# A change to a kernel

A Trainium2 kernel in raw Bass. Each change is traced through the code before it is run; then its result is given, and at the end why.

## The inputs

From the reference program:

~~~python
D_MODEL = 1024
BATCH = 1
SEQ = 1024
DEPTH = 1
DEC_BATCH = 8
DEC_SEQ = 4
PAST_LEN = 8192
PAGE_SIZE = 128
D_CONV = D_MODEL // 2
D_POOL = D_MODEL - D_CONV
D_MIX = D_CONV + D_POOL
CONV_WIDTH = 31
CONV_CTX = CONV_WIDTH - 1
CONV_HEADS = 8
POOL_WINDOWS = (2, 4, 8, 16)
N_POOL_GROUPS = len(POOL_WINDOWS)
POOL_GROUP = D_POOL // N_POOL_GROUPS
POOL_CTX = max(POOL_WINDOWS) - 1
N_MEM = 256
X_HEADS = 4
X_HEAD_DIM = D_MODEL // X_HEADS
D_FF = 4 * D_MODEL
LN_EPS = 1e-5
DN_ALPHA = (2.0 * DEPTH) ** 0.25
DN_BETA = (8.0 * DEPTH) ** -0.25
kernel_name = "hybrid_conv_pool_xattn_decoder_step"
_drawn_inputs = setup_inputs
def setup_inputs(seed: int = 0) -> dict:
    key = jax.random.key(seed)
    ks = iter(jax.random.split(key, 40))
    nrm = lambda shape, scale: jax.random.normal(next(ks), shape, jnp.float32) * scale
    d_in = 2 * D_CONV + D_POOL
    return {
        "x_prompt": nrm((BATCH, SEQ, D_MODEL), 1.0),
        "x_sample": nrm((DEC_BATCH, DEC_SEQ, D_MODEL), 1.0),
        "mem_prompt": nrm((BATCH, N_MEM, D_MODEL), 1.0),
        "cache_mem_k": nrm((DEPTH, DEC_BATCH, N_MEM, X_HEADS, X_HEAD_DIM), 1.0),
        "cache_mem_v": nrm((DEPTH, DEC_BATCH, N_MEM, X_HEADS, X_HEAD_DIM), DN_BETA),
        "state_conv": nrm((DEPTH, DEC_BATCH, CONV_CTX, D_CONV), 0.5),
        "state_pool": nrm((DEPTH, DEC_BATCH, POOL_CTX, D_POOL), 1.0),
        "w_in": nrm((DEPTH, D_MODEL, d_in), D_MODEL ** -0.5),
        "b_in": nrm((DEPTH, d_in), 0.02),
        "conv_w": nrm((DEPTH, CONV_WIDTH, D_CONV), CONV_WIDTH ** -0.5),
        "conv_b": nrm((DEPTH, D_CONV), 0.02),
        "gn_g": 1.0 + nrm((DEPTH, D_CONV), 0.02),
        "gn_b": nrm((DEPTH, D_CONV), 0.02),
        "pool_w": nrm((DEPTH, N_POOL_GROUPS, POOL_GROUP, POOL_GROUP), POOL_GROUP ** -0.5),
        "pool_scale": 1.0 + nrm((DEPTH, D_POOL), 0.1),
        "w_out": nrm((DEPTH, D_MIX, D_MODEL), D_MIX ** -0.5 * DN_BETA),
        "ln1_g": 1.0 + nrm((DEPTH, D_MODEL), 0.02),
        "ln1_b": nrm((DEPTH, D_MODEL), 0.02),
        "xq_w": nrm((DEPTH, D_MODEL, D_MODEL), D_MODEL ** -0.5),
        "xk_w": nrm((DEPTH, D_MODEL, D_MODEL), D_MODEL ** -0.5),
        "xv_w": nrm((DEPTH, D_MODEL, D_MODEL), D_MODEL ** -0.5 * DN_BETA),
        "xo_w": nrm((DEPTH, D_MODEL, D_MODEL), D_MODEL ** -0.5 * DN_BETA),
        "ln2_g": 1.0 + nrm((DEPTH, D_MODEL), 0.02),
        "ln2_b": nrm((DEPTH, D_MODEL), 0.02),
        "w1": nrm((DEPTH, D_MODEL, D_FF), D_MODEL ** -0.5),
        "b1": nrm((DEPTH, D_FF), 0.02),
        "w2": nrm((DEPTH, D_FF, D_MODEL), D_FF ** -0.5 * DN_BETA),
        "b2": nrm((DEPTH, D_MODEL), 0.02),
        "ln3_g": 1.0 + nrm((DEPTH, D_MODEL), 0.02),
        "ln3_b": nrm((DEPTH, D_MODEL), 0.02),
    }
def setup_inputs(seed=0):
    import zlib
    import numpy as np
    out = dict(_drawn_inputs(seed))
    spreads = {}
    factors = {'b_in': 2.689,
     'conv_b': 6.293,
     'gn_g': 21.4,
     'gn_b': 22.128,
     'ln1_g': 2.729,
     'ln1_b': 2.741,
     'ln2_g': 2.706,
     'ln2_b': 2.747,
     'b1': 4.62,
     'b2': 18.826,
     'ln3_g': 7.581,
     'ln3_b': 8.015,
     'pool_scale': 3.84}
    for name, (base, spread) in spreads.items():
        noise = np.random.default_rng([zlib.crc32(name.encode()), seed]).standard_normal(out[name].shape)
        drawn = base * np.exp(spread * noise) if base else spread * noise
        out[name] = __import__('jax').numpy.asarray(drawn.astype(out[name].dtype))
    for name, factor in factors.items():
        out[name] = (out[name] * factor).astype(out[name].dtype)
    return out
~~~

## The kernel

This version passes the check below. Parts that the changes do not touch are left out, as marked.

~~~python
from contextlib import ExitStack
import concourse.bass as bass
from concourse import mybir
P = 128
D = 1024
NB = D // P
TP = 1024
SB, ST = 8, 4
TS = SB * ST
T = TP + TS
D_CONV = 512
CB = D_CONV // P
PB = 4
TAPS = 31
CTX = TAPS - 1
WINDOWS = (2, 4, 8, 16)
PCTX = 15
NMEM = 256
# ... lines 19 to 21 left out
GB = FF // P // FFG
# ... lines 23 to 25 left out
CHUNKS = ((0, 384), (384, 768), (768, 1056))
# ... lines 27 to 29 left out
PIECES += [(slice(k, k + 4), *c) for c in CHUNKS[1:] for k in range(0, NB, 4)]
SLAB = NB * P
EXT = TP + CTX
DEXT = ST + CTX
# ... lines 34 to 40 stand in the diff
COLS = {}
_at = 0
for _name, _n in (("conv_w", CB * TAPS), ("b_in", 12), ("conv_b", 4), ("gn_g", 4), ("gn_b", 4), ("pool_scale", 4),
                  ("ln1_g", 8), ("ln1_b", 8), ("ln2_g", 8), ("ln2_b", 8), ("ln3_g", 8), ("ln3_b", 8),
# ... lines 45 to 50 left out
SIX = {b: 1 for b in range(6)}
LN_MEAN = {6: 2, 7: 1}
def times(n, banks):
    return {b: n * k for b, k in banks.items()}
# ... lines 55 to 62 stand in the diff
          ("T2", SIX, ())]
for _g in range(FFG):
    STAGES += [(f"W1{_g}", *LINEAR), (f"W2{_g}", *LINEAR)]
STAGES += [("C3", LN_MEAN, ()), ("T3", SIX, ())]
FREED, FILLED = {}, {}
_n, _f = {b: 0 for b in range(8)}, {b: 0 for b in range(8)}
for _name, _uses, _silent in STAGES:
    FREED[_name], FILLED[_name] = dict(_n), dict(_f)
# ... lines 71 to 73 left out
def decoder_step(nc, xT, memT, slabs, pool_w, params, consts, conv_state, pool_state, dec_kv,
# ... lines 75 to 78 left out
    AX = mybir.AxisListType.X
# ... lines 80 to 83 left out
    O_Q = O_XL + NB * T * 4
    O_W = O_Q + NB * BLK * 4
    O_KV = O_W + 6 * SLAB * 4
    O_S = O_KV + 32768
    O_PAR = O_S + 4 * T * 4
    O_CON = O_PAR + -(-NPAR // 8) * 32
    O_SMALL = O_CON + NCONST * 4
    def at(name, shape, dt, offset):
        return nc.alloc_sbuf_tensor_at(name, shape, dt, offset=offset)
# ... lines 93 to 96 left out
    qf = at("mix_full", [P, NB, BLK], f32, O_Q)
    mem = at("mem", [P, 2, NB, NMEM], f32r, O_KV + 16384)
    memf = at("mem_full", [P, 2, NB, NMEM], f32, O_KV + 16384)
    raw = at("w_raw", [P, 2, SLAB], f32, O_W)
    raw_slots = [raw[:, b, :].rearrange("p (a n) -> p a n", a=2) for b in range(2)]
    wh = at("w_high", [P, 2, SLAB], f32r, O_W + 2 * SLAB * 4)
    wl = at("w_low", [P, 2, SLAB], f32r, O_W + 4 * SLAB * 4)
    kh = at("k_high", [P, NB, NMEM], f32r, O_KV)
    kl = at("k_low", [P, NB, NMEM], f32r, O_KV + 8192)
# ... lines 106 to 112 stand in the diff
    pth = at("prob_t_high", [P, 2, 4, 2 * P], f32r, O_S + 8192)
    ptl = at("prob_t_low", [P, 2, 4, 2 * P], f32r, O_XH)
    qz = at("dec_q", [P, NB, SB, HEADS * ST], f32, O_XH + 2 * T * 4)
    dkv = at("dec_kv", [P, RING, D], f32, O_XH + 3 * T * 4)
# ... lines 117 to 123 stand in the diff
    par = at("params", [P, NPAR], f32, O_PAR)
    con = at("consts", [P, NCONST], f32, O_CON)
    small = at("small", [P, 80], f32, O_SMALL)
    ones = at("ones", [P, 1], f32, O_SMALL + 320)
    poolw = qf[:, CB - 1, BLK - PB * P:BLK]
    inv128, inv64, ident = con[:, 0:P], con[:, P:2 * P], con[:, 2 * P:3 * P]
    def col(name, i=0, n=1):
        c = COLS[name] + i
        return par[:, c:c + n] if isinstance(c, int) else par[:, bass.ds(c, n)]
    ps = [ctx.enter_context(nc.psum_tensor(f"bank{b}", [P, 512], f32)) for b in range(6)]
    conv_sum = ctx.enter_context(nc.psum_tensor("conv_sum", [P, TP], f32))
    ps += [conv_sum[:, b * 512:(b + 1) * 512] for b in range(2)]
    sems = {}
    def sem(name):
        if name not in sems:
            sems[name] = ctx.enter_context(nc.semaphore(name))
        return sems[name]
    full = [sem(f"bank_full{b}") for b in range(8)]
    free = [sem(f"bank_free{b}") for b in range(8)]
    split_done, used = sem("split_done"), sem("slab_used")
    class Own:
        def __init__(self, eng, name):
            self.eng, self.sem, self.n = eng, sem(name), 0
        def done(self, ins):
            ins.then_inc(self.sem, 1)
            self.n += 1
            return self.n
        def wait(self, n=None):
            self.eng.wait_ge(self.sem, self.n if n is None else n)
        def link(self, ins):
            self.done(ins)
            self.wait()
    def conv_dec(i):
        return qf[:, i, EXT:EXT + SB * DEXT].rearrange("p (b n) -> p b n", b=SB)
    def pool_dec(g):
        return qf[:, CB + g, PEXT:PEXT + SB * DPEXT].rearrange("p (b n) -> p b n", b=SB)
    def by_request(ap):
        return ap.rearrange("p (b n) -> p b n", b=SB)
    def over_blocks(ap, n=NB):
        return ap.unsqueeze(1).broadcast_to([P, n, ap.shape[-1]])
    def slab_arrived(eng, stage, n, p, c, i, last=2):
        b = 3 * p + c
        if c == last:
            eng.wait_ge(used, n + 1)
        else:
            eng.wait_ge(full[b], FILLED[stage][b] + i + 1)
        return b
    def halves(w, p):
        return w[:, p, :].rearrange("p (a n) -> p a n", a=2)
# ... lines 173 to 175 left out
    def _(sp):
        def load(n, p):
            sp.dma_start(raw[:, p, :], slabs[bass.ds(n, 1)].rearrange("a p n -> p (a n)")).then_inc(sem(f"raw_in{p}"), 16)
# ... lines 179 to 197 left out
        def loads(lo, hi):
            with sp.Fori(lo // 2, hi // 2) as i:
                for p in range(2):
                    sp.wait_ge(split_done, 2 * i + p - 1)
                    load(2 * i + p, p)
        loads(2, S_K)
        for n in range(S_K, S_E1):
            k = (n - S_K) % 4
            if n < S_K + 2:
                sp.wait_ge(split_done, n - 1)
# ... lines 208 to 214 stand in the diff
                sp.wait_ge(sem("dec_used"), n - RING + 1)
            sp.dma_start(dkv[:, n % RING, :], dec_kv[n]).then_inc(sem(f"dec_in{n % RING}"), 16)
        loads(S_XO + 4, NSLAB)
        for c, (a, z) in enumerate(CHUNKS):
            for h in range(2):
                sp.wait_ge(sem("x_norm"), NB * (6 + c) + 4 * (h + 1))
                f = slice(4 * h, 4 * h + 4)
                sp.dma_start(yT[:, f, a:z], xf[:, f, a:z]).then_inc(sem("y_out"), 16)
        sp.wait_ge(sem("y_out"), 96)
        sp.wait_ge(sem("k_out"), 16)
        sp.wait_ge(sem("v_out"), 16)
        for i in range(CB):
            sp.wait_ge(sem(f"conv_out{i}"), 32)
        for g in range(PB):
            sp.wait_ge(sem(f"pool_out{g}"), 32)
# ... lines 230 to 235 stand in the diff
        def split(n, p, turn, own=0):
            pool.wait_ge(sem(f"raw_in{p}"), 16 * (turn + 1 - own // 4))
            if not (isinstance(n, int) and n < 2):
                pool.wait_ge(used, n - 1)
                pool.sem_inc(sem("slot_turned"), 1)
            pool.tensor_tensor(wh[:, p, :], raw[:, p, :], one, ALU.mult).then_inc(high_done, 1)
            pool.wait_ge(high_done, n + 1 - own)
            pool.tensor_tensor(wl[:, p, :], raw[:, p, :], wh[:, p, :].bitcast(f32), ALU.subtract).then_inc(split_done, 1)
        def splits(lo, hi):
            with pool.Fori(lo // 2, hi // 2) as i:
                for p in range(2):
                    split(2 * i + p, p, i, MEM_SLABS if lo >= S_E1 else 0)
        def restore(b):
            pool.tensor_tensor(xf[:, b, :], xh[:, b, :].bitcast(f32), xl[:, b, :].bitcast(f32), ALU.add)\
                .then_inc(sem("x_restored"), 1)
        def square_sum(n, *blocks):
            scr = s3 if n == 3 else s
# ... lines 253 to 281 stand in the diff
            restore(b)
        split(31, 1, 15, MEM_SLABS)
        splits(32, 34)
        split(34, 0, 17, MEM_SLABS)
        pool.wait_ge(sem("gn_n"), CB)
        pool.memset(inv64, 1.0 / D).then_inc(sem("inv_d_set"), 1)
# ... lines 288 to 334 left out
    def _(pe):
        def take(b, n):
            if not (isinstance(n, int) and n == 0):
                pe.wait_ge(free[b], n)
# ... lines 339 to 342 left out
        def slab_chunk(stage, p, c, i, parts, a, z, ready, signal):
            b = 3 * p + c
            take(b, FREED[stage][b] + i)
            for k in range(NB):
# ... lines 347 to 349 left out
                high, low = parts(k, a, z)
                last = product(ps[b][:, 0:z - a], wh[:, p, w], wl[:, p, w], high, low, k == 0, k == NB - 1)
            last.then_inc(signal, 1)
        def slab(stage, n, p, i, parts, chunks=CHUNKS, ready=None, after=None):
# ... lines 354 to 358 left out
        def pair_by_chunks(stage, n0, ready):
            for c, (a, z) in enumerate(CHUNKS):
                for p in range(2):
                    if c == 0:
                        pe.wait_ge(split_done, n0 + p + 1)
# ... lines 364 to 368 left out
        def x_parts(k, a, z):
# ... lines 370 to 372 left out
        def pairs(stage, n0, lo, hi, parts, chunks=CHUNKS, ready=None):
            with pe.Fori(lo, hi) as i:
                for p in range(2):
                    slab(stage, n0 + 2 * i + p, p, i, parts, chunks, ready)
        def first_pair(stage, n0, parts, chunks=CHUNKS, ready=None):
            for p in range(2):
                slab(stage, n0 + p, p, 0, parts, chunks, ready if p == 0 else None)
        def x_ready(c, k):
# ... lines 381 to 389 stand in the diff
                pe.wait_ge(sem("split_half"), 2 * i + p + 1)
                take(3 * p, FREED["K"][3 * p] + i)
                for k in range(NB):
                    if k == 4:
                        pe.wait_ge(split_done, S_K + 2 * i + p + 1)
# ... lines 395 to 406 stand in the diff
                if z > TP:
                    last = pe.matmul(ps[b][:, zp - a:z - a], w, pool_dec(g)[:, :, PCTX:DPEXT], start=True, stop=True)
                last.then_inc(full[b], 1)
        for i in range(4):
            for p in range(2):
                pe.wait_ge(sem("split_half"), S_V - S_K + 2 * i + p + 1)
                for mt in range(2):
# ... lines 414 to 419 stand in the diff
                        if mt == 0 and k == 2:
                            pe.wait_ge(split_done, S_V + 2 * i + p + 1)
                        w = slice(k * 256, (k + 1) * 256)
                        last = product(ps[b][:, o:o + 256], mem[:, 0, 4 * p + k, m], mem[:, 1, 4 * p + k, m],
                                       wh[:, p, w], wl[:, p, w], p == 0 and k == 0, p == 1 and k == 3)
                    if mt == 1:
# ... lines 426 to 438 stand in the diff
                    if after and m == 1:
                        after(c)
        def gn_means(i):
            for c, (a, z) in enumerate(CHUNKS):
# ... lines 443 to 445 left out
                pe.matmul(ps[b][:, 0:z - a], inv64, qf[:, i, a:z], start=True, stop=True).then_inc(full[b], 1)
        def gn_variances(i):
# ... lines 448 to 455 left out
            if i == CB - 1:
                last.then_inc(full[6], 1)
        def gn_spread(i):
            for c, (a, z) in enumerate(CHUNKS):
                u = 3 * i + c
                b = 6 + u % 2
# ... lines 462 to 469 stand in the diff
            gn_means(i)
        half_slab("E1", S_E1 + 2, 0, 2, CB)
        for i in range(CB):
            gn_variances(i)
        half_slab("E1", S_E1 + 3, 1, 3, CB, blocks=(0,))
        pe.wait_ge(sem("gn_select"), 1)
# ... lines 476 to 479 left out
        def ln_pivot(n):
            pe.wait_ge(sem("ln_y"), n)
            for c, (a, z) in enumerate(CHUNKS):
                b = 6 + c % 2
                take(b, FREED[f"C{n}"][b] + c // 2)
                pe.matmul(ps[b][:, 0:z - a], inv128, xf[:, 0, a:z], start=True, stop=True).then_inc(full[b], 1)
        def ln_stats(n, c):
            a, z = CHUNKS[c]
            src = s3 if n == 3 else s
# ... lines 489 to 491 left out
            pe.matmul(ps[c][:, 0:z - a], inv64, src[:, 0, a:z], start=True, stop=False)
            pe.matmul(ps[c][:, 0:z - a], inv64, xf[:, NB - 1, a:z], start=False, stop=True).then_inc(full[c], 1)
            pe.wait_ge(sem("ln_sq7"), 3 * (n - 1) + c + 1)
# ... lines 495 to 502 stand in the diff
        half_slab("E2", S_E2 + 3, 1, 3, 0, after=lambda c: ln_stats(1, c - 1) if c else None)
        ln_stats(1, 2)
        def x_normed(n):
            def ready(c, k):
# ... lines 507 to 510 left out
        def scores(t):
            for h in range(HEADS):
# ... lines 513 to 516 left out
                for k in range(2):
                    f = 2 * h + k
                    tok = slice(t * P, (t + 1) * P)
# ... lines 520 to 546 left out
        pe.wait_ge(sem("kv_low"), 2)
# ... lines 548 to 641 left out
    def _(act):
        own = Own(act, "act_own")
        for i, (f, a, z) in enumerate(PIECES):
            act.wait_ge(sem(f"x_in{i}"), 16)
            act.copy(xh[:, f, a:z], xf[:, f, a:z]).then_inc(sem("x_high"), 1)
# ... lines 647 to 669 stand in the diff
                if z > TP:
                    own.done(ins)
                    ins = act.activation(pool_dec(g)[:, :, PCTX:DPEXT], by_request(ps[b][:, zp - a:z - a]),
                                         ACT.Identity, bias=col("b_in", 2 * CB + g))
# ... lines 674 to 682 stand in the diff
        def slab_high(n):
            p, k, turn = n % 2, (n - S_K) % 4, (n - S_K) // 4
            before = S_K // 2 if k < 2 else 0
            act.wait_ge(sem(f"raw_in{k}"), 16 * (before + turn + 1))
# ... lines 687 to 722 stand in the diff
        for i in range(CB):
            act.wait_ge(sem("gn_d"), 3 * (i + 1))
            act.activation(qf[:, i, T:2 * T], qf[:, i, 0:T], ACT.Square).then_inc(sem("gn_sq"), 1)
        act.wait_ge(full[6], FILLED["GV"][6] + 1)
        act.activation(s[0:GROWS, 0, 0:CHUNKS[0][1]], ps[6][0:GROWS, 0:CHUNKS[0][1]], ACT.Sqrt, bias=par[0:GROWS, COLS["eps"]:COLS["eps"] + 1])\
            .then_inc(free[6], 1)
        for i in range(CB):
# ... lines 730 to 732 left out
            act.wait_ge(sem("gn_out"), i + 1)
            act.copy(q[:, i, 0, :], qf[:, i, T:2 * T]).then_inc(sem("mix_high"), 1)
        def ln(n, scr):
# ... lines 736 to 741 stand in the diff
                if j >= 2:
                    act.wait_ge(sem("ln_sq_used"), (NB - 2) * (n - 1) + j - 1)
                act.activation(scr[:, 3 if j else 1, :], xf[:, j, :], ACT.Square).then_inc(sem("ln_sq"), 1)
# ... lines 745 to 749 left out
            def mean_square(c):
                a, z = CHUNKS[c]
                act.wait_ge(full[c], FILLED[f"T{n}"][c] + 1)
                act.activation(scr[:, 0, a:z], ps[c][:, 0:z - a], ACT.Square).then_inc(sem("ln_mean_sq"), 1)
                if n == 3:
                    act.wait_ge(full[3 + c], FILLED["T3"][3 + c] + 1)
                    act.copy(scr[:, 1, a:z], ps[c][:, 0:z - a]).then_inc(sem("ln_mean_kept"), 1)
# ... lines 757 to 760 left out
            def affine(c, half):
                a, z = CHUNKS[c]
                for j in range(4 * half, 4 * half + 5):
                    if j < 4 * half + 4:
# ... lines 765 to 768 left out
                        act.activation(xf[:, j, a:z], xf[:, j, a:z], ACT.Identity, scale=col(f"ln{n}_g", j),
                                       bias=col(f"ln{n}_b", j)).then_inc(sem("x_norm"), 1)
# ... lines 771 to 791 left out
        def prob_exp(t):
            for h in range(HEADS):
# ... lines 794 to 799 left out
                ins = act.activation(prob[:, t % 2, h * NMEM:(h + 1) * NMEM], ps[b][:, (h % 2) * NMEM:(h % 2 + 1) * NMEM],
# ... lines 801 to 864 left out
        for g in range(FFG):
            stage, n0 = f"W1{g}", S_FF + g * 2 * GB
            for i in range(GB // 2):
                for p in range(2):
                    j = 2 * i + p
                    for c, (a, z) in enumerate(CHUNKS):
                        done = 24 * g + 3 * j + c
# ... lines 872 to 880 left out
    def _(dve):
        own = Own(dve, "dve_own")
        stt, tt, ts = dve.scalar_tensor_tensor, dve.tensor_tensor, dve.tensor_scalar
        for i, (f, a, z) in enumerate(PIECES):
            dve.wait_ge(sem("x_high"), i + 1)
            tt(xl[:, f, a:z], xf[:, f, a:z], xh[:, f, a:z].bitcast(f32), ALU.subtract).then_inc(sem("x_low"), 1)
        dve.wait_ge(sem("mem_high"), 1)
        tt(mem[:, 1], memf[:, 1], mem[:, 0].bitcast(f32), ALU.subtract).then_inc(sem("mem_low"), 1)
        dve.wait_ge(sem("const_in"), 32)
        dve.wait_ge(sem("pad_done"), 2)
        def tap(i, k):
            u, w = qf[:, i, k:k + TP], col("conv_w", TAPS * i + k)
            if k == 0:
                dve.wait_ge(sem("u_done"), 2 * (i + 1))
                return ts(conv_sum[:], u, w, col("conv_b", i), ALU.mult, ALU.add)
            out = qf[:, i, 0:TP] if k == TAPS - 1 else conv_sum[:]
            return stt(out, u, w, conv_sum[:], ALU.mult, ALU.add)
# ... lines 898 to 910 stand in the diff
            if hi == TAPS:
# ... lines 912 to 953 stand in the diff
            for c, (a, z) in enumerate(CHUNKS):
                b = 3 * m + c
                if b == 5:
                    dve.wait_ge(used, S_E1 + turn + 1)
                else:
                    dve.wait_ge(full[b], FILLED["E1"][b] + turn + 1)
# ... lines 960 to 967 stand in the diff
                b = 6 + u % 2
                dve.wait_ge(full[b], FILLED["GM"][b] + u // 2 + 1)
# ... lines 970 to 981 stand in the diff
        e1_join(5)
        dve.wait_ge(free[6], FREED["GV"][6] + 1)
        dve.reciprocal(s[0:GROWS, 0, 0:CHUNKS[0][1]], s[0:GROWS, 0, 0:CHUNKS[0][1]]).then_inc(sem("gn_rstd"), 1)
        e1_join(6)
        for i in range(CB):
            for c, (a, z) in enumerate(CHUNKS):
                u = 3 * i + c
                b = 6 + u % 2
                dve.wait_ge(full[b], FILLED["GT"][b] + u // 2 + 1)
                tt(qf[:, i, a:z], qf[:, i, a:z], ps[b][:, 0:z - a], ALU.mult).then_inc(free[b], 1)
            for u in (3 * i + 1, 3 * i + 2):
                dve.wait_ge(free[6 + u % 2], FREED["GT"][6 + u % 2] + u // 2 + 1)
            dve.sem_inc(sem("gn_n"), 1)
        for i in range(CB):
            dve.wait_ge(sem("mix_high"), 3 * PB + i + 1)
            tt(q[:, i, 1, :], qf[:, i, T:2 * T], q[:, i, 0, :].bitcast(f32), ALU.subtract).then_inc(sem("mix_low"), 1)
        e1_join(7)
        dve.wait_ge(sem("k_out"), 16)
        tt(kl[:], kf[:], kh[:].bitcast(f32), ALU.subtract).then_inc(sem("kv_low"), 1)
# ... lines 1001 to 1003 left out
        tt(vl[:], vf[:], vh[:].bitcast(f32), ALU.subtract).then_inc(sem("kv_low"), 1)
# ... lines 1005 to 1015 left out
        def ln_last(n, scr, join):
# ... lines 1017 to 1031 left out
            def centre(c, h):
# ... lines 1033 to 1035 left out
                ins = tt(x4, x4, over_blocks(ps[c][:, 0:z - a], 4), ALU.subtract)
# ... lines 1037 to 1116 left out
        def normalise(t):
            for j in range(2):
# ... lines 1119 to 1121 left out
                for h in (2 * j, 2 * j + 1):
                    head = prob[:, t % 2, h * NMEM:(h + 1) * NMEM]
# ... lines 1124 to 1134 left out
        def o_low(i, hh):
            for j in range(2):
                b = 6 + j
                dve.wait_ge(sem("o_high"), 2 * (2 * i + hh) + j + 1)
                f, tok = 4 * hh + 2 * j, slice(2 * P * i, 2 * P * (i + 1))
# ... lines 1140 to 1183 left out
        for g in range(FFG):
            n0 = S_FF + g * 2 * GB
            for j in range(GB):
                p = j % 2
                for c, (a, z) in enumerate(CHUNKS):
                    done = 24 * g + 3 * j + c
# ... lines 1190 to 1209 left out
def kernel(x_prompt, x_sample, mem_prompt, cache_mem_k, cache_mem_v, state_conv, state_pool,
# ... lines 1211 to 1219 left out
    def blocks(w, k=NB):
        w = np.asarray(w)
        return w.reshape(k, P, -1, P).transpose(2, 1, 0, 3).reshape(-1, P, k * P)
    def paired(w):
# ... lines 1224 to 1237 stand in the diff
        cols.append(np.asarray(v[0]).reshape(-1, P).T)
    ramp = np.array([[1.0 / min(t + 1, w) for t in range(16)] for w in WINDOWS], np.float32).reshape(1, -1)
    fixed = [np.repeat(ramp, P, 0), np.full((P, 1), EPS, np.float32),
             np.pad(np.repeat(np.eye(2, dtype=np.float32) / 64, 64, 0), ((0, 0), (GROWS - 2, GROWS - 2)))]
# ... lines 1242 to 1261 left out
    for name, shape in outs.items():
# ... lines 1263 to 1274 left out
~~~

## The check

Each version is built for the chip and then run in the instruction-level simulator with its race detector on. The run must end, and the outputs must be finite and agree with the reference within bounds. A version can fail by a data race, a semaphore race, a deadlock, NaN or inf, wrong values, a read of memory that it has not written, or a refusal by the build. The simulator fills memory that was never written with NaN and refuses most reads of bytes that still belong to an earlier tile.

## Change 1, to the kernel above

~~~diff
--- before.py
+++ after.py
@@ -34,7 +34,9 @@
 PEXT = TP + PCTX
 DPEXT = ST + PCTX
 BLK = 2 * T
-S_A, S_P, S_K, S_V, S_E1, S_E2, S_XQ, S_XO, S_FF = 0, 8, 12, 20, 28, 32, 36, 44, 52
+S_IN, S_K, S_V, S_E1, S_E2, S_XQ, S_XO, S_FF = 0, 12, 20, 28, 32, 36, 44, 52
+VALUE, GATE, POOLED = (0, 2, 6, 10), (1, 3, 7, 11), (9, 8, 5, 4)
+POOL_BANKS = (2, 5, 0, 3)
 MEM_SLABS = S_E1 - S_K
 NSLAB = S_FF + FFG * 2 * GB
 GROWS = 3 * 2 * CB
@@ -55,8 +57,8 @@
 LINEAR = (times(4, SIX), (2, 5))
 ONE_BANK = ({0: 4, 3: 4}, (0, 3))
 HALVES = (times(4, SIX), (5,))
-STAGES = [("A", *LINEAR), ("P", times(2, SIX), (2, 5)), ("K", *ONE_BANK), ("PM", times(2, SIX), ()),
-          ("V", {0: 1, 1: 1, 3: 1, 4: 1}, (3, 4)), ("E1", *HALVES), ("GM", {6: 6, 7: 6}, ()), ("GV", {6: 1}, ()), ("GT", {6: 6, 7: 6}, ()),
+STAGES = [("IN", times(6, SIX), (2, 5)), ("K", *ONE_BANK), ("V", {0: 1, 1: 1, 3: 1, 4: 1}, (3, 4)),
+          ("PM", {b: 3 for b in POOL_BANKS}, ()), ("E1", *HALVES), ("GM", {6: 6, 7: 6}, ()), ("GV", {6: 1}, ()), ("GT", {6: 6, 7: 6}, ()),
           ("E2", *HALVES), ("C1", LN_MEAN, ()), ("T1", SIX, ()),
           ("XQ", *LINEAR), ("ATT", {0: 4, 1: 4, 2: 4, 3: 4, 4: 8, 5: 8, 6: 8, 7: 8}, ()),
           ("DEC", {0: 6, 1: 6, 2: 3, 3: 2, 4: 4, 5: 4, 6: 4, 7: 4}, tuple(range(8))), ("XO", *LINEAR), ("C2", LN_MEAN, ()),
@@ -106,7 +108,7 @@
     kf = at("k_full", [P, NB, NMEM], f32, O_KV + 8192)
     vh = at("v_high", [P, 2, D], f32r, O_KV + 16384)
     vl = at("v_low", [P, 2, D], f32r, O_KV + 24576)
-    vf = at("v_full", [P, 2, D], f32, O_KV + 24576)
+    vf = at("v_full", [P, 2, D], f32, O_S + 2 * T * 4)
     s = at("scratch", [P, 4, T], f32, O_S)
     raw_slots += [s[:, b, 0:SLAB].rearrange("p (a n) -> p a n", a=2) for b in range(2)]
     prob = at("prob", [P, 2, HEADS * NMEM], f32, O_S)
@@ -117,7 +119,8 @@
     dprob = at("dec_prob", [HEADS * ST, SB, NMEM], f32, O_S)
     dpt = at("dec_prob_t", [P, SB, 2, HEADS * ST], f32, O_S + 8192)
     dout = at("dec_out", [P, 2, D], f32, O_XH)
-    gsel = at("gn_select", [GROWS, GROWS, P // 2], f32, O_S + 2 * T * 4)
+    gsel = at("gn_select", [GROWS, GROWS, P // 2], f32, O_S + 2048)
+    sums = at("window_sums", [P, 2, T], f32, O_KV)
     acc = at("ffn_sum", [P, NB, T], f32, O_KV)
     relu = at("relu", [P, 2, T], f32, O_KV + NB * T * 4)
     s3 = at("ln3_scratch", [P, 4, T], f32, O_XH)
@@ -208,7 +211,10 @@
             elif n >= S_K + 4:
                 sp.wait_ge(split_done, n - 3)
             sp.dma_start(raw_slots[k], slabs[n].rearrange("p (a n) -> p a n", a=2)).then_inc(sem(f"raw_in{k}"), 16)
-        loads(S_E1, S_XO + 4)
+        for p in range(2):
+            sp.wait_ge(split_done, S_E1 - 3 + p)
+            load(S_E1 + p, p)
+        loads(S_E1 + 2, S_XO + 4)
         sp.wait_ge(sem("x_restored"), 2 * NB)
         for n in range(4 * SB):
             if n >= RING:
@@ -230,6 +236,7 @@
     @block.gpsimd
     def _(pool):
         high_done = sem("high_done")
+        own = Own(pool, "pool_own")
         one = ones[:].broadcast_to([P, SLAB])
         pool.memset(ones[:], 1.0).then_inc(sem("one_set"), 1)
         pool.wait_ge(sem("one_set"), 1)
@@ -253,29 +260,97 @@
             for j in blocks:
                 pool.wait_ge(sem("ln_sq"), (NB - 1) * (n - 1) + j + 1)
                 pool.tensor_tensor(scr[:, 1, :], scr[:, 1, :], scr[:, 3, :], ALU.add).then_inc(sem("ln_sq_used"), 1)
+        def low(n):
+            p = n % 2
+            pool.wait_ge(sem("in_w_high"), n - 1)
+            pool.tensor_tensor(wl[:, p, :], raw[:, p, :], wh[:, p, :].bitcast(f32), ALU.subtract).then_inc(split_done, 1)
+        def mem_low(k, turn):
+            p = k % 2
+            for a in range(2):
+                pool.wait_ge(sem("mem_w_high"), 8 * turn + 2 * k + a + 1)
+                pool.sem_inc(sem("slot_turned"), 1)
+                pool.tensor_tensor(halves(wl, p)[:, a], raw_slots[k][:, a], halves(wh, p)[:, a].bitcast(f32), ALU.subtract)\
+                    .then_inc(split_done if a else sem("split_half"), 1)
+        def gated(i):
+            for c in range(3):
+                pool.wait_ge(free[3 + c], FREED["IN"][3 + c] + GATE[i] // 2 + 1)
+            pool.tensor_tensor(qf[:, i, CTX:EXT], s[:, 3, 0:TP], s[:, 2, 0:TP], ALU.mult).then_inc(sem("u_done"), 1)
+            pool.tensor_tensor(conv_dec(i)[:, :, CTX:DEXT], by_request(s[:, 3, TP:T]), by_request(s[:, 2, TP:T]),
+                               ALU.mult).then_inc(sem("u_done"), 1)
+        def level(g, w):
+            if w == 1:
+                return qf[:, CB + g, 0:PEXT], pool_dec(g)
+            j = (w.bit_length() - 1) % 2
+            n, nd, o = PEXT - (w - 1), DPEXT - (w - 1), 1200 + 160 * j
+            return sums[:, j, 0:n], qf[:, CB + g, o:o + SB * nd].rearrange("p (b n) -> p b n", b=SB)
+        def widen(g, w):
+            if w == 1:
+                pool.wait_ge(sem("pool_out%d" % g), 32)
+            (cur, cdec), (nxt, ndec) = level(g, w), level(g, 2 * w)
+            n, nd = nxt.shape[-1], ndec.shape[-1]
+            own.done(pool.tensor_tensor(nxt, cur[:, w:w + n], cur[:, 0:n], ALU.add))
+            own.link(pool.tensor_tensor(ndec, cdec[:, :, w:w + nd], cdec[:, :, 0:nd], ALU.add))
+        def window_mean(g):
+            wn = WINDOWS[g]
+            (cur, cdec), sdec = level(g, wn), pool_dec(g)
+            tok = qf[:, CB + g, PCTX:PEXT]
+            lead = PCTX - (wn - 1)
+            head = small[:, 64:80]
+            own.link(pool.tensor_tensor(head, cur[:, lead:lead + 16], col("ramp", 16 * g, 16), ALU.mult))
+            own.link(pool.tensor_tensor(head, head, tok[:, 0:16], ALU.subtract))
+            mean, mdec, now = cur[:, lead:lead + TP], cdec[:, :, lead:lead + ST], sdec[:, :, PCTX:DPEXT]
+            own.done(pool.tensor_scalar(mean, mean, 1.0 / wn, None, ALU.mult))
+            own.link(pool.tensor_scalar(mdec, mdec, 1.0 / wn, None, ALU.mult))
+            own.done(pool.tensor_tensor(now, mdec, now, ALU.subtract))
+            own.link(pool.tensor_tensor(tok, mean, tok, ALU.subtract))
+            own.link(pool.tensor_copy(tok[:, 0:16], head))
+            pool.sem_inc(sem("delta_done"), 1)
         split(0, 0, 0)
         split(1, 1, 0)
         pool.memset(qf[:, 0:CB, 0:CTX], 0.0).then_inc(sem("pad_done"), 1)
         pool.memset(qf[:, CB:NB, 0:PCTX], 0.0).then_inc(sem("pad_done"), 1)
-        for i in range(CB):
-            split(2 + 2 * i, 0, 1 + i)
-            for b in range(6):
-                pool.wait_ge(free[b], FREED["A"][b] + i + 1)
-            pool.tensor_tensor(qf[:, i, CTX:EXT], s[:, 3, 0:TP], s[:, 2, 0:TP], ALU.mult).then_inc(sem("u_done"), 1)
-            pool.tensor_tensor(conv_dec(i)[:, :, CTX:DEXT], by_request(s[:, 3, TP:T]), by_request(s[:, 2, TP:T]),
-                               ALU.mult).then_inc(sem("u_done"), 1)
-            split(3 + 2 * i, 1, 1 + i)
-        splits(10, 12)
-        with pool.Fori(0, MEM_SLABS // 4) as i:
+        pool.wait_ge(sem("const_in"), 32)
+        low(2)
+        gated(0)
+        low(3)
+        low(4)
+        low(5)
+        gated(1)
+        low(6)
+        widen(3, 1)
+        widen(3, 2)
+        widen(3, 4)
+        low(7)
+        widen(3, 8)
+        window_mean(3)
+        low(8)
+        widen(2, 1)
+        widen(2, 2)
+        low(9)
+        gated(2)
+        widen(2, 4)
+        low(10)
+        window_mean(2)
+        low(11)
+        widen(1, 1)
+        widen(1, 2)
+        window_mean(1)
+        mem_low(0, 0)
+        widen(0, 1)
+        window_mean(0)
+        mem_low(1, 0)
+        mem_low(2, 0)
+        gated(3)
+        mem_low(3, 0)
+        with pool.Fori(1, MEM_SLABS // 4 - 1) as i:
             for k in range(4):
-                p = k % 2
-                for a in range(2):
-                    pool.wait_ge(sem("mem_w_high"), 8 * i + 2 * k + a + 1)
-                    pool.sem_inc(sem("slot_turned"), 1)
-                    pool.tensor_tensor(halves(wl, p)[:, a], raw_slots[k][:, a], halves(wh, p)[:, a].bitcast(f32), ALU.subtract)\
-                        .then_inc(split_done if a else sem("split_half"), 1)
+                mem_low(k, i)
+        for k in range(4):
+            mem_low(k, MEM_SLABS // 4 - 1)
+            if k:
+                restore(k - 1)
         splits(28, 30)
-        for b in range(4):
+        for b in range(3, NB):
             restore(b)
         split(30, 0, 15, MEM_SLABS)
         for b in range(4, NB):
@@ -381,9 +456,8 @@
             for i, (f, a, _) in enumerate(PIECES):
                 if (k, CHUNKS[c][0]) == (f.start, a):
                     pe.wait_ge(sem("x_low"), i + 1)
-        first_pair("A", S_A, x_parts, ready=x_ready)
-        pairs("A", S_A, 1, 4, x_parts)
-        pairs("P", S_P, 0, 2, x_parts)
+        first_pair("IN", S_IN, x_parts, ready=x_ready)
+        pairs("IN", S_IN, 1, 6, x_parts)
         pe.wait_ge(sem("mem_low"), 1)
         with pe.Fori(0, 4) as i:
             for p in range(2):
@@ -395,12 +469,14 @@
                     w = slice(k * P, (k + 1) * P)
                     last = product(ps[3 * p][:, 0:NMEM], wh[:, p, w], wl[:, p, w], mem[:, 0, k], mem[:, 1, k], k == 0, k == 7)
                 last.then_inc(used, 1)
-        pe.wait_ge(sem("pool_w_in"), 16)
-        for g in range(PB):
-            pe.wait_ge(sem("delta_done"), 2 * (g + 1))
-            for c, (a, z) in enumerate(CHUNKS):
-                b = 3 * (g % 2) + c
-                take(b, FREED["PM"][b] + g // 2)
+        def pool_map(g):
+            if g == 0:
+                pe.wait_ge(sem("pool_w_in"), 16)
+                pe.wait_ge(sem("delta_done"), PB)
+            for c, (a, z) in enumerate(CHUNKS):
+                turn, b = divmod(3 * g + c, 4)
+                b = POOL_BANKS[b]
+                take(b, FREED["PM"][b] + turn)
                 w = poolw[:, g * P:(g + 1) * P]
                 zp = min(z, TP)
                 last = pe.matmul(ps[b][:, 0:zp - a], w, qf[:, CB + g, PCTX + a:PCTX + zp], start=True, stop=True)
@@ -414,6 +490,8 @@
                     b = 3 * mt + i // 2
                     if p == 0 and i % 2 == 0:
                         take(b, FREED["V"][b])
+                    if mt == 1 and i >= 2:
+                        pool_map(2 * (i - 2) + p)
                     m = slice(mt * P, (mt + 1) * P)
                     o = (i % 2) * 256
                     for k in range(4):
@@ -426,13 +504,15 @@
                         last.then_inc(used, 1)
                     elif p == 1 and i % 2 == 1:
                         last.then_inc(full[b], 1)
-        def half_slab(stage, n, p, turn, k0, after=None, blocks=(0, 1)):
+        def half_slab(stage, n, p, turn, k0, after=None, blocks=(0, 1), ready=None):
             pe.wait_ge(split_done, n + 1)
             for m in blocks:
                 for c, (a, z) in enumerate(CHUNKS):
                     b = 3 * m + c
                     take(b, FREED[stage][b] + turn)
                     for k in range(4):
+                        if ready and m == 0 and c == 0:
+                            pe.wait_ge(sem("mix_low"), ready + k)
                         w = slice((m * 4 + k) * P, (m * 4 + k + 1) * P)
                         last = product(ps[b][:, 0:z - a], wh[:, p, w], wl[:, p, w], *q_parts(k0 + k, a, z), k == 0, k == 3)
                     last.then_inc(used if b == 5 else full[b], 1)
@@ -462,8 +542,7 @@
                 take(b, FREED["GT"][b] + u // 2)
                 row = 2 * (CB * c + i)
                 pe.matmul(ps[b][:, 0:z - a], gsel[:, row:row + 2, :], s[0:GROWS, 0, 0:z - a], start=True, stop=True).then_inc(full[b], 1)
-        pe.wait_ge(sem("mix_low"), PB)
-        half_slab("E1", S_E1, 0, 0, CB)
+        half_slab("E1", S_E1, 0, 0, CB, ready=1)
         half_slab("E1", S_E1 + 1, 1, 1, CB)
         pe.wait_ge(sem("conv_kept"), CB)
         for i in range(CB):
@@ -495,8 +574,7 @@
             take(3 + c, FREED[f"T{n}"][3 + c])
             pe.matmul(ps[3 + c][:, 0:z - a], inv64, src[:, 1, a:z], start=True, stop=False)
             pe.matmul(ps[3 + c][:, 0:z - a], inv64, src[:, 3, a:z], start=False, stop=True).then_inc(full[3 + c], 1)
-        pe.wait_ge(sem("mix_low"), PB + CB)
-        half_slab("E2", S_E2, 0, 0, 0)
+        half_slab("E2", S_E2, 0, 0, 0, ready=PB + 1)
         ln_pivot(1)
         half_slab("E2", S_E2 + 1, 1, 1, 0)
         half_slab("E2", S_E2 + 2, 0, 2, 0)
@@ -647,23 +725,32 @@
         act.wait_ge(sem("mem_in"), 16)
         act.copy(mem[:, 0], memf[:, 1]).then_inc(sem("mem_high"), 1)
         act.wait_ge(sem("const_in"), 32)
-        for i in range(CB):
+        def in_high(n):
+            p = n % 2
+            act.wait_ge(sem(f"raw_in{p}"), 16 * (n // 2 + 1))
+            act.wait_ge(used, n - 1)
+            act.copy(wh[:, p, :], raw[:, p, :]).then_inc(sem("in_w_high"), 1)
+        def gate_part(i, n, j, func, bias):
+            p = n % 2
+            for c, (a, z) in enumerate(CHUNKS):
+                b = slab_arrived(act, "IN", n, p, c, n // 2)
+                act.activation(s[:, j, a:z], ps[b][:, 0:z - a], func, bias=col("b_in", bias)).then_inc(free[b], 1)
+        def value(i):
             if i >= 1:
                 act.wait_ge(sem("u_done"), 2 * i)
-            for c, (a, z) in enumerate(CHUNKS):
-                b = slab_arrived(act, "A", S_A + 2 * i, 0, c, i)
-                act.activation(s[:, 3, a:z], ps[b][:, 0:z - a], ACT.Identity, bias=col("b_in", i)).then_inc(free[b], 1)
-            for c, (a, z) in enumerate(CHUNKS):
-                b = slab_arrived(act, "A", S_A + 2 * i + 1, 1, c, i)
-                act.activation(s[:, 2, a:z], ps[b][:, 0:z - a], ACT.Sigmoid, bias=col("b_in", CB + i)).then_inc(free[b], 1)
+            gate_part(i, VALUE[i], 3, ACT.Identity, i)
+        def gate(i):
+            gate_part(i, GATE[i], 2, ACT.Sigmoid, CB + i)
+        def conv_outputs(i):
             act.wait_ge(sem("u_done"), 2 * (i + 1))
             act.dma_start(conv_p[:, i], qf[:, i, EXT - CTX:EXT]).then_inc(sem(f"conv_out{i}"), 16)
             act.wait_ge(sem("conv_state_in"), 16 * CB)
             act.dma_start(conv_s[:, i], conv_dec(i)[:, :, ST:DEXT]).then_inc(sem(f"conv_out{i}"), 16)
         def pool_inputs(g):
-            p, turn = g % 2, g // 2
-            for c, (a, z) in enumerate(CHUNKS):
-                b = slab_arrived(act, "P", S_P + g, p, c, turn)
+            n = POOLED[g]
+            p, turn = n % 2, n // 2
+            for c, (a, z) in enumerate(CHUNKS):
+                b = slab_arrived(act, "IN", n, p, c, turn)
                 zp = min(z, TP)
                 ins = act.activation(qf[:, CB + g, PCTX + a:PCTX + zp], ps[b][:, 0:zp - a], ACT.Identity,
                                      bias=col("b_in", 2 * CB + g))
@@ -674,9 +761,12 @@
                 ins.then_inc(free[b], 1)
                 if z > TP:
                     own.wait()
-                    act.wait_ge(free[b], FREED["P"][b] + turn + 1)
-            act.wait_ge(free[3 * p], FREED["P"][3 * p] + turn + 1)
-            act.wait_ge(free[3 * p + 1], FREED["P"][3 * p + 1] + turn + 1)
+                    act.wait_ge(free[b], FREED["IN"][b] + turn + 1)
+        def pool_outputs(g):
+            n = POOLED[g]
+            p, turn = n % 2, n // 2
+            act.wait_ge(free[3 * p], FREED["IN"][3 * p] + turn + 1)
+            act.wait_ge(free[3 * p + 1], FREED["IN"][3 * p + 1] + turn + 1)
             act.wait_ge(sem("pool_state_in"), 16 * PB)
             act.dma_start(pool_p[:, g], qf[:, CB + g, PEXT - PCTX:PEXT]).then_inc(sem(f"pool_out{g}"), 16)
             act.dma_start(pool_s[:, g], pool_dec(g)[:, :, ST:DPEXT]).then_inc(sem(f"pool_out{g}"), 16)
@@ -687,36 +777,82 @@
             act.wait_ge(used, n - 1)
             for a in range(2):
                 act.copy(halves(wh, p)[:, a], raw_slots[k][:, a]).then_inc(sem("mem_w_high"), 1)
-        for g in range(PB - 1):
-            pool_inputs(g)
+        value(0)
+        in_high(2)
+        gate(0)
+        in_high(3)
+        conv_outputs(0)
+        value(1)
+        in_high(4)
+        gate(1)
+        in_high(5)
+        conv_outputs(1)
+        pool_inputs(3)
+        in_high(6)
+        pool_outputs(3)
+        pool_inputs(2)
+        in_high(7)
+        pool_outputs(2)
+        value(2)
+        in_high(8)
+        gate(2)
+        in_high(9)
+        conv_outputs(2)
+        pool_inputs(1)
+        in_high(10)
+        pool_outputs(1)
+        pool_inputs(0)
+        in_high(11)
+        pool_outputs(0)
+        value(3)
         slab_high(S_K)
-        pool_inputs(PB - 1)
+        gate(3)
         slab_high(S_K + 1)
+        act.wait_ge(sem("delta_done"), PB)
         for j in range(NB):
             slab_high(S_K + 2 + j)
             b = slab_arrived(act, "K", S_K + j, j % 2, 0, j // 2, last=0)
             act.copy(kf[:, j, :], ps[b][:, 0:NMEM]).then_inc(sem("k_full"), 1)
             act.copy(kh[:, j, :], ps[b][:, 0:NMEM]).then_inc(free[b], 1)
+            if j == 3:
+                conv_outputs(3)
         act.wait_ge(sem("k_full"), NB)
         act.dma_start(kT, kf[:]).then_inc(sem("k_out"), 16)
-        for g in range(PB):
-            banks = [3 * (g % 2) + c for c in range(3)]
-            act.wait_ge(full[banks[2]], FILLED["PM"][banks[2]] + g // 2 + 1)
-            for c, (a, z) in enumerate(CHUNKS):
-                b = banks[c]
-                act.wait_ge(full[b], FILLED["PM"][b] + g // 2 + 1)
+        def pool_high(g):
+            turn, b = divmod(3 * g + 2, 4)
+            b = POOL_BANKS[b]
+            act.wait_ge(full[b], FILLED["PM"][b] + turn + 1)
+            for c, (a, z) in enumerate(CHUNKS):
+                turn, b = divmod(3 * g + c, 4)
+                b = POOL_BANKS[b]
+                act.wait_ge(full[b], FILLED["PM"][b] + turn + 1)
                 act.activation(q[:, CB + g, 0, a:z], ps[b][:, 0:z - a], ACT.Copy, scale=col("pool_scale", g))\
                     .then_inc(sem("mix_high"), 1)
-        for n in range(S_V + 2, S_E1):
+        def v_part(i):
+            act.wait_ge(used, S_V + 4 * (i + 1))
+            act.wait_ge(full[i], FILLED["V"][i] + 1)
+            w = slice(i * 512, (i + 1) * 512)
+            for mt in range(2):
+                b = 3 * mt + i
+                ins = act.copy(vf[:, mt, w], ps[b][:])
+                if i == 0:
+                    ins.then_inc(free[b], 1)
+                else:
+                    ins.then_inc(sem("v_full"), 1)
+                    act.copy(vh[:, mt, w], ps[b][:]).then_inc(free[b], 1)
+        for n in range(S_V + 2, S_V + 6):
             slab_high(n)
-        act.wait_ge(used, S_E1)
-        for b in (0, 1, 3, 4):
-            mt, i = divmod(b, 3)
-            if mt == 0:
-                act.wait_ge(full[b], FILLED["V"][b] + 1)
-            w = slice(i * 512, (i + 1) * 512)
-            act.copy(vf[:, mt, w], ps[b][:]).then_inc(sem("v_full"), 1)
-            act.copy(vh[:, mt, w], ps[b][:]).then_inc(free[b], 1)
+        v_part(0)
+        pool_high(0)
+        slab_high(S_V + 6)
+        pool_high(1)
+        slab_high(S_V + 7)
+        pool_high(2)
+        pool_high(3)
+        v_part(1)
+        act.wait_ge(free[3], FREED["V"][3] + 1)
+        for mt in range(2):
+            act.copy(vh[:, mt, 0:512], vf[:, mt, 0:512]).then_inc(sem("v_full"), 1)
         act.wait_ge(sem("v_full"), 4)
         act.dma_start(v_out, vf[:]).then_inc(sem("v_out"), 16)
         act.copy(gsel[:], ident[0:GROWS, 0:GROWS].unsqueeze(2).broadcast_to([GROWS, GROWS, P // 2])).then_inc(sem("gn_select"), 1)
@@ -736,6 +872,8 @@
             for c, (a, z) in enumerate(CHUNKS):
                 b = 6 + c % 2
                 act.wait_ge(full[b], FILLED[f"C{n}"][b] + c // 2 + 1)
+                if n == 1 and c == 0:
+                    act.wait_ge(sem("kv_low"), 2)
                 act.copy(scr[:, 2, a:z], ps[b][:, 0:z - a]).then_inc(free[b], 1)
             for j in range(NB - 1):
                 act.wait_ge(sem("ln_d"), (NB - 1) * (n - 1) + j + 1)
@@ -898,13 +1036,16 @@
         def sample_conv(i):
             dve.wait_ge(sem("conv_state_in"), 16 * CB)
             w = col("conv_w", TAPS * i, TAPS).unsqueeze(1).broadcast_to([P, SB, TAPS])
-            tmp = qf[:, i, EXT + SB * DEXT:EXT + SB * DEXT + SB * TAPS].rearrange("p (b n) -> p b n", b=SB)
-            dst = by_request(s[:, i % 2, TP:T])
+            n = SB * TAPS
             for t in range(ST):
-                own.link(tt(tmp, conv_dec(i)[:, :, t:t + TAPS], w, ALU.mult))
-                own.link(dve.tensor_reduce(dst[:, :, t:t + 1], tmp, AX, ALU.add))
+                tmp = conv_sum[:, t * n:(t + 1) * n].rearrange("p (b n) -> p b n", b=SB)
+                own.done(tt(tmp, conv_dec(i)[:, :, t:t + TAPS], w, ALU.mult))
+            own.wait()
+            dst = small[:, 32 * (i % 2):32 * (i % 2) + TS]
+            own.link(dve.tensor_reduce(dst, conv_sum[:, 0:ST * n].rearrange("p (m n) -> p m n", n=TAPS), AX, ALU.add))
             dve.wait_ge(sem(f"conv_out{i}"), 32)
-            ts(qf[:, i, TP:T], s[:, i % 2, TP:T], col("conv_b", i), None, ALU.add).then_inc(sem("conv_kept"), 1)
+            ts(by_request(qf[:, i, TP:T]), dst.rearrange("p (t b) -> p b t", t=ST), col("conv_b", i), None, ALU.add)\
+                .then_inc(sem("conv_kept"), 1)
         def conv(i, lo=0, hi=TAPS):
             for k in range(lo, hi):
                 own.link(tap(i, k))
@@ -912,42 +1053,15 @@
                 sample_conv(i)
         def mix_low(g):
             for c, (a, z) in enumerate(CHUNKS):
-                b = 3 * (g % 2) + c
+                b = POOL_BANKS[(3 * g + c) % 4]
                 dve.wait_ge(sem("mix_high"), 3 * g + c + 1)
                 stt(q[:, CB + g, 1, a:z], ps[b][:, 0:z - a], col("pool_scale", g), q[:, CB + g, 0, a:z].bitcast(f32),
                     ALU.mult, ALU.subtract).then_inc(free[b], 1)
             for c in range(3):
-                b = 3 * (g % 2) + c
-                dve.wait_ge(free[b], FREED["PM"][b] + g // 2 + 1)
+                turn, b = divmod(3 * g + c, 4)
+                b = POOL_BANKS[b]
+                dve.wait_ge(free[b], FREED["PM"][b] + turn + 1)
             dve.sem_inc(sem("mix_low"), 1)
-        def window(g):
-            dve.wait_ge(sem("pool_out%d" % g), 32)
-            src, sdec = qf[:, CB + g, 0:PEXT], pool_dec(g)
-            n, nd, w = PEXT, DPEXT, 1
-            cur, cdec = src, sdec
-            base = CB + g
-            while w < WINDOWS[g]:
-                j = 2 + (w.bit_length() - 1) % 2
-                n, nd = n - w, nd - w
-                nxt = s[:, j, 0:n]
-                o = 1200 + 160 * (j - 2)
-                ndec = qf[:, base, o:o + SB * nd].rearrange("p (b n) -> p b n", b=SB)
-                tt(nxt, cur[:, w:w + n], cur[:, 0:n], ALU.add).then_inc(own.sem, 1)
-                tt(ndec, cdec[:, :, w:w + nd], cdec[:, :, 0:nd], ALU.add).then_inc(own.sem, 1)
-                own.n += 2
-                own.wait()
-                cur, cdec, w = nxt, ndec, 2 * w
-            wn = WINDOWS[g]
-            tok = qf[:, base, PCTX:PEXT]
-            lead = PCTX - (wn - 1)
-            head = small[:, 64:80]
-            own.link(tt(head, cur[:, lead:lead + 16], col("ramp", 16 * g, 16), ALU.mult))
-            own.link(tt(head, head, tok[:, 0:16], ALU.subtract))
-            own.link(stt(tok, cur[:, lead:lead + TP], 1.0 / wn, tok, ALU.mult, ALU.subtract))
-            own.link(dve.tensor_copy(tok[:, 0:16], head))
-            dve.sem_inc(sem("delta_done"), 1)
-            stt(sdec[:, :, PCTX:DPEXT], cdec[:, :, lead:lead + ST], 1.0 / wn, sdec[:, :, PCTX:DPEXT],
-                ALU.mult, ALU.subtract).then_inc(sem("delta_done"), 1)
         def e1_join(j):
             dve.wait_ge(sem("x_restored"), j + 1)
             m, turn = j % 2, j // 2
@@ -960,8 +1074,6 @@
                 stt(xf[:, j, a:z], xf[:, j, a:z], ALPHA, ps[b][:, 0:z - a], ALU.mult, ALU.add).then_inc(free[b], 1)
         for i in range(CB - 1):
             conv(i)
-        for g in range(PB):
-            window(g)
         def gn_centre(i):
             for c, (a, z) in enumerate(CHUNKS):
                 u = 3 * i + c
@@ -970,12 +1082,21 @@
                 tt(qf[:, i, a:z], qf[:, i, a:z], ps[b][:, 0:z - a], ALU.subtract).then_inc(free[b], 1)
                 dve.wait_ge(free[b], FREED["GM"][b] + u // 2 + 1)
                 dve.sem_inc(sem("gn_d"), 1)
-        conv(CB - 1, 0, 8)
-        for g in range(PB):
-            mix_low(g)
-        conv(CB - 1, 8)
-        for j in range(4):
-            e1_join(j)
+        conv(CB - 1, 0, 14)
+        mix_low(0)
+        conv(CB - 1, 14, 17)
+        mix_low(1)
+        conv(CB - 1, 17, 20)
+        mix_low(2)
+        conv(CB - 1, 20, 22)
+        mix_low(3)
+        conv(CB - 1, 22, 25)
+        e1_join(0)
+        conv(CB - 1, 25, 29)
+        e1_join(1)
+        conv(CB - 1, 29)
+        e1_join(2)
+        e1_join(3)
         for i in range(CB):
             gn_centre(i)
         e1_join(4)
@@ -1224,14 +1345,16 @@
         return blocks(w, 4).reshape(4, 2, P, 4 * P).transpose(0, 2, 1, 3).reshape(4, P, SLAB)
     x = np.concatenate([np.asarray(x_prompt).reshape(TP, D), np.asarray(x_sample).reshape(TS, D)])
     win = blocks(w_in[0])
-    order = [n for i in range(CB) for n in (i, CB + i)]
+    order = [0] * 12
+    for i in range(4):
+        order[VALUE[i]], order[GATE[i]], order[POOLED[i]] = i, CB + i, 2 * CB + i
     ff = []
     up, down = blocks(w1[0]), np.asarray(w2[0]).reshape(FFG, D, D)
     for g in range(FFG):
         ff += [up[g * GB:(g + 1) * GB], blocks(down[g])]
     wo = np.asarray(w_out[0])
     wv = np.asarray(xv_w[0]).reshape(2, 4, P, 4, 256).transpose(3, 0, 2, 1, 4).reshape(NB, P, SLAB)
-    slabs = np.concatenate([win[order], win[8:12], blocks(xk_w[0]), wv,
+    slabs = np.concatenate([win[order], blocks(xk_w[0]), wv,
                             paired(wo[D_CONV:]), paired(wo[:D_CONV]), blocks(xq_w[0]), blocks(xo_w[0])] + ff)
     cols = [np.asarray(conv_w[0]).reshape(TAPS, CB, P).transpose(2, 1, 0).reshape(P, -1)]
     for v in (b_in, conv_b, gn_g, gn_b, pool_scale, ln1_g, ln1_b, ln2_g, ln2_b, ln3_g, ln3_b, b1, b2):
~~~

### Trace

1. Hunks in order.
   - Constants: slabs 0..11 become one stage "IN" with the orders VALUE, GATE and POOLED. POOL_BANKS is (2,5,0,3).
   - STAGES: IN uses 6 on each of banks 0..5, and PM moves behind V with 3 uses on each of 4 banks.
   - Buffers: `vf` moves to O_S+8448 and `gsel` to O_S+2048. `sums` is new at O_KV.
   - SP: the loads of slabs 28 and 29 get their own waits.
   - Pool: `low`, `mem_low`, `gated`, `widen` and `window_mean` are added. The `split` calls for slabs 2..11 are removed, and `restore` is interleaved.
   - PE: one IN loop, `pool_map` inside V, and `ready` in `half_slab`.
   - ACT: `in_high`, `gate_part`, `conv_outputs`, `pool_outputs`, `pool_high` and `v_part`, plus a `kv_low` wait in `ln`.
   - DVE: `sample_conv` works in PSUM, `mix_low` uses new banks, `window` is gone, and `conv` and `e1_join` are interleaved.
   - Host: slab order.

2. Slab order. VALUE (0,2,6,10), GATE (1,3,7,11) and POOLED (9,8,5,4) cover 0..11 once each. The host fills `order` with i, CB+i and 2*CB+i, which match the bias indices used on ACT. Values are on even slabs (banks 0..2) and gates on odd ones (banks 3..5), so `free[3 + c]` at GATE[i]//2+1 names the right banks.

3. `gated` waits only for free[3..5], where the old code waited for all six. Is s[:,3] safe? The value activations precede the gate activations on ACT, and the Trainium skill's PSUM page calls the ScalarE queue strict FIFO. A finished gate activation therefore follows the value ones. This leans on in-order completion but shows no counterexample.

4. IN interlock, first trips. ACT: value(0), in_high(2) with used>=1, gate(0), in_high(3), then conv_outputs(0) needing u_done 2. Pool: low(2), gated(0), low(3). gated(0) needs gate(0), issued before in_high(3), so there is no cycle.
   Middle: low(6) needs in_high(6), which follows pool_inputs(3) on slab 4, whose low is done. widen(3,1) needs pool_out3, issued right after in_high(6). low(8) needs value(2) on slab 6 and u_done 4 from gated(1), both earlier.
   Last: gated(3) follows mem_low(2), which needs slab_high(14) on ACT behind `delta_done` >= 4. window_mean(0) supplies the fourth before mem_low(1). This phase runs through.

5. `sums` is [P,2,1056] f32, 8448 bytes at O_KV, over `kh` and the first 256 bytes of `kf`. ACT writes those only after `act.wait_ge(sem("delta_done"), PB)`. Level 2 is 1038 wide, inside 1056. Decode levels are at most 8*18=144 at 1200 and 1360, clear of pool_dec's end at 1039+152=1191. Each `own.link` waits for both adds before the next level.

6. `vf` covers O_S+8448..16640, rows 2 and 3 of `s`. Its first write is in v_part(0), after conv_outputs(3) waited for u_done 8, so gated(3) has read those rows. `gsel` covers O_S+2048..8192, over raw slots 2 and 3. Its write follows `used` >= 28, which PE reaches only after the lows of slabs 26 and 27. The 384-column statistics end at byte 1536, below 2048.

7. V and PM. v_part(0) waits used >= 24, reached when slab 23 ends. pool_map(0) inside slab 24 takes banks 2, 5, 0, and bank 0 is freed by v_part(0), which ACT reaches after slab_high(25) with used>=24. pool_map(1) takes 3, 2, 5, with bank 2 at turn 1 freed by mix_low(0). pool_map(2) in slab 26 takes 0, 3, 2, the latter two freed by mix_low(1). ACT's pool_high(1) comes before slab_high(27), so that order can advance. pool_map(3) takes 5, 0, 3 at turn 2. Each bank gets three uses, as the table says.

8. SP for E1. Slab 28 reuses raw slot 0, last holding slab 24, and `split_done` >= 25 covers it. Slab 29 waits for 26, covering slab 25. In `split` for n=28, raw_in0 must reach 16*(14+1-4)=176. The loads on it are 6 from IN and 4 from K/V, and slab 28 is the eleventh: 176. That count holds.

9. The other count in `split` is `pool.wait_ge(high_done, n + 1 - own)`, a line outside every hunk. Who increments `high_done`? Only the `wh` multiply in `split` shows `.then_inc(high_done, 1)`.
   Before the change, `split` ran for slabs 0..11, giving 12. Slabs 12..27 went by ACT's `mem_w_high`, which `own`=MEM_SLABS=16 subtracts. At n=28 the multiply made it 13, and the wait was 28+1-16=13.
   Now only `split(0, 0, 0)` and `split(1, 1, 0)` run first. Slabs 2..11 go through `low`, which waits for `in_w_high` and increments `split_done` only. ACT's `in_high` increments `in_w_high`, and `mem_low` increments `slot_turned`, `split_half` and `split_done`.

10. Does anything make up the missing ten? MEM_SLABS = S_E1 - S_K is still 28-12=16, and `splits` still passes MEM_SLABS when lo >= S_E1. Pool's new `own` object is shadowed by the integer parameter of `split`, so it alters nothing. In `splits(28, 30)`, i=14, p=0: the multiply brings `high_done` to 3 and Pool waits for 13. Any later `split` on Pool sits behind this wait.

11. Consequences. The low half of slab 28 is never made, so `split_done` stays at 28. PE's `half_slab("E1", S_E1, ...)` waits for `split_done` >= 29. DVE reaches e1_join(0) after tap 24 of the last channel block and waits for x_restored, already met by the interleaved restores, then for full[0] of E1, which never arrives. SP's load of slab 30 waits for 29 as well.

12. Remaining places. `sample_conv` uses 4*248=992 PSUM columns of `conv_sum` after the last tap's link, then reduces into small[:,0:64], clear of Pool's head at 64:80. The t-major result is rearranged to p b t, which fits the output. E1's `ready` waits for mix_low 1..4, supplied by mix_low(0..3) on DVE ahead of e1_join(0). `slot_turned` loses ten increments; any waiter on it is among lines left out.

13. Weighing. The `high_done` shortfall is on every schedule: 3 against 13, with the only incrementing engine blocked on the wait. The riskiest new ordering before it, the value rows in `gated`, rests on ScalarE's FIFO order. The forecast is a hang at Pool's first E1 split.

Verdict before the run: it deadlocks (chance of passing: 4 in 100).

### Result

The version deadlocked.

~~~text
DeadlockException: Deadlock detected!
simulate(): machine quiescent with 25 timeline(s) still parked — deadlock:
  core 0 I-10328: parked on SemWait { wait: SyncWait { sync_type: semaphore, id: 116, ant_name: Some("split_done"), wait_mode: sem_ge_reg, wait_value: None, wait_reg: Some("SP_tmp_174") }, receive_overhead_ns: 0 }
  core 0 I-1573: parked on SemWait { wait: SyncWait { sync_type: semaphore, id: 116, ant_name: Some("split_done"), wait_mode: sem_ge_imm, wait_value: Some(29), wait_reg: None }, receive_overhead_ns: 12 }
  core 0 I-551: parked on SemWait { wait: SyncWait { sync_type: semaphore, id: 154, ant_name: Some("high_done"), wait_mode: sem_ge_imm, wait_value: Some(13), wait_reg: None }, receive_overhead_ns: 35 }
  core 0 I-7085: parked on SemWait { wait: SyncWait { sync_type: semaphore, id: 204, ant_name: Some("gn_d"), wait_mode: sem_ge_imm, wait_value: Some(3), wait_reg: None }, receive_overhead_ns: 8 }
[cut]
~~~

## Trying a fix

Steps 9 and 10 hold the fault: Pool (I-551) waits for `high_done` at 13 with only 3 increments made. A repair of the threshold has to subtract the 26 slabs, 2..27, whose high halves ACT makes; `own` also feeds the `raw_in` count and stays. The same hunk restores blocks 4..7 twice, over the results of `e1_join`, so the old second loop goes too.

~~~diff
--- before.py
+++ after.py
@@ -247,5 +247,5 @@
                 pool.sem_inc(sem("slot_turned"), 1)
             pool.tensor_tensor(wh[:, p, :], raw[:, p, :], one, ALU.mult).then_inc(high_done, 1)
-            pool.wait_ge(high_done, n + 1 - own)
+            pool.wait_ge(high_done, n + 1 - (S_E1 - 2 if own else 0))
             pool.tensor_tensor(wl[:, p, :], raw[:, p, :], wh[:, p, :].bitcast(f32), ALU.subtract).then_inc(split_done, 1)
         def splits(lo, hi):
@@ -354,6 +354,4 @@
             restore(b)
         split(30, 0, 15, MEM_SLABS)
-        for b in range(4, NB):
-            restore(b)
         split(31, 1, 15, MEM_SLABS)
         splits(32, 34)
~~~

At n=28 the multiply brings `high_done` to 3 and the wait becomes 28+1-26=3; every later split adds one to both. Slabs 0 and 1 keep their waits. With one restore per block, `x_restored` stands at 8 after E1, as before the change. The risk left is a fault beyond the old hang, such as a left-out wait on `slot_turned`, which has ten fewer increments, or a race among the moved buffers. A pass is more likely than not. Chance of passing: 77 in 100.

The patched version passed the check.

The run confirms that the two hunks together pass; the patched version was not run on a chip. The `high_done` hunk cures the fault with no added order and keeps the change. That every later `split` keeps the two sides level rests partly on calls in the lines left out. Removing the second restore loop was not tested alone, so its need rests on reading. The try says that the second pass lies over the results of `e1_join` for blocks 4 to 7. That can happen only for 4 and 5: the joins of 6 and 7 need slab 31, whose `split` follows the second restores on Pool. It gives up the old place of restores 4 to 7 behind `split(30, ...)`, which now follows them all; shortening `range(3, NB)` to block 3 would mend the same overlap.

## Why change 1 failed

The rule comes from the code: a `wait_ge` opens only if enough increments reach its semaphore. Before the change slabs 2 to 11 went through `split`, so subtracting MEM_SLABS for K and V alone made the threshold exact.

The second fault has its own rule: a block must be restored before `e1_join` updates it in place, and not again until that result has been used and its `xl` written anew. The wait in `e1_join(4)` counts restores and is already met by the first pass, so nothing orders it against a second one. The four extra restores also raise `x_restored` by four, so the wait of SP for `2 * NB` could open before the last four restores that it is meant to cover. No run showed this fault.

A chip would hang on the first fault too. The Trainium skill's page on debugging hangs names unsatisfiable semaphore waits as a cause.

The trace in hindsight. The forecast of the trace was right. Step 9 decided it by asking who still increments `high_done`, and steps 10 and 11 followed the shortfall to the `high_done` and `split_done` waits that the message prints; these three steps hold.

Step 3 left a doubt about `gated` waiting on three banks, and step 12 one about `slot_turned` losing ten increments, whose waiters, if any, were left out. The patched version keeps both, so the check accepts them; this settles nothing about the chip.

The trace did not compare `for b in range(3, NB)` with the following `for b in range(4, NB)`. The double restore therefore went unnamed until the try, and the patched version no longer has it.

To carry over. When a change moves iterations out of a helper that increments a semaphore, recount every later wait on that semaphore, whether its threshold is a constant or is computed from an index, including lines outside the diff.
